# A change to a kernel

A Trainium2 kernel in raw Bass. Each change is traced through the code before it is run; then its result is given, and at the end why.

## The inputs

From the reference program:

~~~python
D_MODEL = 1024
BATCH = 1
SEQ = 128
DEPTH = 2
DEC_BATCH = 1
DEC_SEQ = 512
PAST_LEN = 128
GRID_W = 64
ROPE_THETA = 10000.0
EPS = 1e-6
Q_BLOCK = 128
N_BRANCH = 4
BRANCH_W = D_MODEL // 4
GDN_HEADS = 4
GDN_DK = BRANCH_W // GDN_HEADS
GDN_DV = BRANCH_W // GDN_HEADS
GDN_CHUNK = 64
CONV_K = 5
DIFF_HEADS = 4
DIFF_DV = BRANCH_W // DIFF_HEADS
DIFF_DQK = DIFF_DV // 2
SGU_GROUPS = 4
SGU_DIM = BRANCH_W // SGU_GROUPS
SPATIAL_CHUNK = 128
GQA_HEADS = 4
GQA_KV_HEADS = 2
GQA_DH = BRANCH_W // GQA_HEADS
N_GROUPS = 4
EXPERTS_PER_GROUP = 4
N_EXPERTS = N_GROUPS * EXPERTS_PER_GROUP
TOP_K_INNER = 2
D_EXPERT = D_MODEL // 4
IN_COLS = sum(IN_WIDTHS)
kernel_name = 'hybrid_diffusion_prefix_trunk'
~~~

The reference program's inputs, by name, type and shape:

~~~text
x_prompt: float32 [1, 128, 1024]
x_sample: float32 [1, 512, 1024]
state_gdn: float32 [1, 2, 2, 4, 64, 64]
cache_diff_k: float32 [1, 2, 128, 4, 64]
cache_diff_v: float32 [1, 2, 128, 4, 64]
cache_gqa_k: float32 [1, 2, 128, 2, 64]
cache_gqa_v: float32 [1, 2, 128, 2, 64]
c: float32 [1, 1024]
c_ctx: float32 [1024]
ada_w: float32 [2, 1024, 6144]
ada_b: float32 [2, 6144]
norm1: float32 [2, 1024]
norm2: float32 [2, 1024]
w_in: float32 [2, 1024, 6928]
gdn_conv: float32 [2, 5, 768]
gdn_a_log: float32 [2, 2, 4]
gdn_dt_bias: float32 [2, 2, 4]
gdn_norm: float32 [2, 64]
diff_lambda: float32 [2, 4, 32]
diff_norm: float32 [2, 64]
sgu_norm: float32 [2, 256]
sgu_ws: float32 [2, 4, 128, 128]
sgu_b: float32 [2, 4, 128]
gqa_qnorm: float32 [2, 64]
gqa_knorm: float32 [2, 64]
w_branch: float32 [2, 4, 256, 1024]
w_out: float32 [2, 1024, 1024]
moe_wg: float32 [2, 1024, 4]
moe_bg: float32 [2, 4]
moe_we: float32 [2, 1024, 16]
moe_be: float32 [2, 16]
moe_w1: float32 [2, 16, 1024, 256]
moe_w3: float32 [2, 16, 1024, 256]
moe_w2: float32 [2, 16, 256, 1024]
final_norm: float32 [1024]
~~~

## The kernel

This version passes the check below. Parts that the changes do not touch are left out, as marked.

~~~python
import math
from contextlib import ExitStack
import numpy as np
import concourse.bass as bass
from concourse import mybir
F32 = mybir.dt.float32
I32 = mybir.dt.int32
ALU = mybir.AluOpType
ACT = mybir.ActivationFunctionType
AX = mybir.AxisListType
P = 128
D = 1024
KD = D // P
DEPTH = 2
CTX, LAT = 128, 512
T = CTX + LAT
NT = T // P
EPS = 1e-6
GRID_W = 64
H = 4
DK = 64
# ... lines 22 to 26 left out
TOK_COLS = 2064
GATE_COL = QKV_COLS + TOK_COLS
C_GATE, C_AB, C_QB, C_KB, C_VB, C_U, C_V, C_QD, C_KD, C_VD = 0, 256, 272, 528, 784, 1040, 1296, 1552, 1808, 1936
NE, NG, EPG, FE = 16, 4, 4, 256
HS = 64
HU = 36
# ... lines 33 to 47 left out
    parts, at, where = [], 0, {}
# ... lines 49 to 74 left out
        ar, ac = row[:, None] * inv[None, :], col[:, None] * inv[None, :]
# ... lines 76 to 79 left out
    put("first", np.tile(4.0 - np.arange(4), (P, 1)))
# ... lines 81 to 94 left out
PTOK = MODB + 4 * D
MERGED = PTOK
OT = PTOK + NT * D
QPRE = PTOK + NT * TOK_COLS
OALL = QPRE + NQKV * CONV_IN
RING = OALL + NT * D
RING_WORDS = 12288
TMP = RING + RING_WORDS
ARENA = max(TMP + 2048, NS * 6144 + 6400)
class Own:
    def __init__(self, eng, sem):
        self.eng, self.sem, self.n = eng, sem, {}
    def tell(self, ins, sem):
        self.n[sem.name] = self.n.get(sem.name, 0) + 1
        ins.then_inc(sem, 1)
        self.eng.wait_ge(sem, self.n[sem.name])
    def link(self, ins):
        self.tell(ins, self.sem)
    def send(self, ins, sem):
        self.n[sem.name] = self.n.get(sem.name, 0) + 1
        ins.then_inc(sem, 1)
    def settle(self, sem):
        self.eng.wait_ge(sem, self.n[sem.name])
def build(nc, a, outs, where):
    ctx = ExitStack()
    ds = bass.ds
    with ctx:
# ... lines 122 to 128 left out
        slots = sb("slots", [P, NT * 2], I32)
        slot_cols = sb("slot_cols", [P, MT, 1], I32)
        slot_ids = slot_cols[:, :, :].rearrange("p j o -> p (j o)")
        wrow = sb("wrow", [P, HU + 1, 1], I32)
        slot_col = sb("slot_col", [P, NT * 2, 1], I32)
        psum = ctx.enter_context(nc.psum_tensor("psum", [P, 8, 512], F32))
        mod_rows = nc.dram_tensor("mod_rows", [DEPTH, 2, 6 * D], F32).ap()
# ... lines 136 to 138 left out
        decay_dram = nc.dram_tensor("decay_rows", [2 * H, LAT], F32).ap()
# ... lines 140 to 143 left out
        def ar(at, *shape):
            n = int(np.prod(shape))
            v = arena[:, at:at + n]
            if len(shape) == 2:
                v = v.rearrange("p (a b) -> p a b", b=shape[1])
            elif len(shape) == 3:
                v = v.rearrange("p (a b c) -> p a b c", b=shape[1], c=shape[2])
            return v
        def sm(at, *shape):
            n = int(np.prod(shape))
            v = small[:, at:at + n]
            if len(shape) == 2:
                v = v.rearrange("p (a b) -> p a b", b=shape[1])
            elif len(shape) == 3:
                v = v.rearrange("p (a b c) -> p a b c", b=shape[1], c=shape[2])
            return v
        def bank(i, n=1):
            return psum[:, i:i + n, :].rearrange("p a b -> p (a b)")
# ... lines 162 to 181 left out
        def bc(v, shape, axis):
            return v.unsqueeze(axis).broadcast_to([P, *shape])
        eps_col = sm(0, 1)
# ... lines 185 to 191 left out
        def load_ada_rows(eng, layer, i0, n, bias, norm, gain, sem):
            for c in range(4):
                q = slice(CT * c, CT * (c + 1))
                src = a["ada_b"][ds(layer, 1), i0 * D:(i0 + n) * D].rearrange("a (i c j) -> c (a i) j", i=n, c=4)[c]
                eng.dma_start(bias[q, :, :], src.partition_broadcast(CT)).then_inc(sem, 16)
                if norm:
                    src = a[norm][ds(layer, 1), :].rearrange("a (c j) -> c (a j)", c=4)[c]
                    eng.dma_start(gain[q, :], src.partition_broadcast(CT)).then_inc(sem, 16)
        def load_ada_half(sp, layer, i, kh, slot, sem):
            src = a["ada_w"][ds(layer, 1), kh * 512:(kh + 1) * 512, i * D:(i + 1) * D]
            sp.dma_start(slot, src.rearrange("a (k p) n -> p (a k) n", p=P)).then_inc(sem, 16)
# ... lines 203 to 216 left out
        def store_ada(sp, layer, i0, n, src, sem):
            dst = mod_rows[ds(layer, 1), :, i0 * D:(i0 + n) * D].rearrange("a s (i c j) -> s c (a i) j", i=n, c=4)
            for st in range(2):
                sp.dma_start(dst[st], src[st:P:CT, :, :]).then_inc(sem, 16)
# ... lines 221 to 226 left out
        def copy_cols(own, b, done):
            for i in range(2):
                src = psum[:, b, 2 * i * P:2 * (i + 1) * P].rearrange("p (w c s) -> p s c w", w=2, c=4)[:, 0:2]
                own.send(nc.vector.tensor_copy(mcol[:, 2 * i:2 * i + 2, :].rearrange("p s (c w) -> p s c w", c=4), src), done)
        def row_of(layer, st, at):
            return mod_rows[ds(layer, 1), st, at:at + D].rearrange("a n -> (a n)").partition_broadcast(P)
        N_NAMES = ("h_out gate_w w0 w1 w2 own_a own_v std xm nt_ps nt_done proj_ps evac_a evac_v aw rows_in mod_ps "
                   "row_done stored_mod ")
        X_NAMES = "f1 st0 st1 xt_ps xt_done h_ps sig hdn ht_ps ht_done y_ps y_v g2 fused "
        PN = sems("first", N_NAMES + "ctx_in lat_in ident_in consts_in cond_loaded sig cond_ready aw0 aw1 aw2 aw3 rows0_in mod0_ps row0_done "
                           "cols_ps cols")
        XN = sems("next", N_NAMES + X_NAMES)
        W = {n: ctx.enter_context(nc.semaphore(n)) for n in "gl_ps gl_done gw0 gw1 gs0 gs1 gs2".split()}
        XF = sems("last", X_NAMES + "gain own_a own_v std done out")
        G = sems("gdn", "conv_in tiny_in own_a own_v own_p conv sig silu sq ssq sqrt qkn tr_ps tr_done ab_abs "
# ... lines 242 to 252 stand in the diff
        ptok = ar(PTOK, NT, TOK_COLS)
        qpre = ar(QPRE, NQKV, CONV_IN)
        slotN = ada_slot(OALL)
        rowsN, biasN, gainN = ar(OALL + 4096, 3, 256), ar(MODB, 3, 256), ar(TMP + 2048, 256)
# ... lines 257 to 260 left out
        for n, (at, w) in enumerate(chunks):
# ... lines 262 to 269 left out
        HT = T // 2
# ... lines 271 to 284 left out
        def load_later_chunks(sp, S, layer):
# ... lines 286 to 296 left out
            sp.wait_ge(S["xm"], NT)
# ... lines 298 to 304 left out
        def evacuate(i, copy):
            n, kind, x0, x1, x2 = items[i]
            src = psum[:, 4 + i % 4, :]
# ... lines 308 to 312 left out
        def turn_tile(pe, S, t):
            pe.wait_ge(S["xm"], t + 1)
# ... lines 315 to 320 left out
        def project_all(pe, S, turned):
            def project(i, k0, k1):
                n, kind, x0, x1, x2 = items[i]
                first = i == 0 or items[i - 1][0] != n
# ... lines 325 to 371 left out
            own.tell(nc.vector.tensor_scalar(xm2[:, t % 2, :], h[:, t, :], rstd[:, t:t + 1], None, ALU.mult), S["xm"])
# ... lines 373 to 388 left out
        with nc.Block() as block:
            @block.sync
            def _(sp):
                sp.dma_start(ar(0, KD), a["c_ctx"].rearrange("(k p) -> p k", p=P),
                             allow_slow_non_contiguous=True).then_inc(PN["cond_loaded"], 16)
                sp.dma_start(ar(KD, KD), a["c"][0].rearrange("(k p) -> p k", p=P),
                             allow_slow_non_contiguous=True).then_inc(PN["cond_loaded"], 16)
# ... lines 396 to 463 left out
        def move_gates(sp, l, items):
            for i in items:
# ... lines 466 to 470 left out
                half = (part % 2) * HT
# ... lines 472 to 476 left out
        def gate_filler(pe, l, first):
            issued = [first]
            def fill(n):
                for _ in range(min(n, GITEMS * KD - issued[0])):
# ... lines 481 to 487 left out
                    f, half = (part // 2) * P, (part % 2) * HT
# ... lines 489 to 506 left out
        for l in range(DEPTH):
            qkv = ar(MODB, NQKV, CONV_OUT)
            o_all = ar(OALL, NT, D)
# ... lines 510 to 554 left out
            def half(x, s, which):
# ... lines 556 to 581 left out
            with nc.Block() as block:
                @block.sync
                def _(sp):
                    clear(sp, "first" if l == 0 else "next")
                    clear(sp, "gathers")
                    for k in range(CONV):
                        sp.dma_start(convw[:, k, :], a["gdn_conv"][ds(l, 1), k, :].rearrange("a (c p) -> p (a c)", p=P),
                                     allow_slow_non_contiguous=True).then_inc(G["conv_in"], 16)
# ... lines 590 to 791 left out
                def _(act):
# ... lines 793 to 803 left out
                    for c in range(4):
# ... lines 805 to 809 left out
                        own.tell(nc.scalar.activation(sig[:, c % 2, :], bank(2 * (c % 2), 2)[:, 0:CONV_OUT], ACT.Sqrt,
                                                      bias=eps64_col if c < 2 else eps_col,
                                                      scale=float(DK) if c < 2 else 1.0), G["sqrt"])
# ... lines 813 to 831 left out
                    def load_decays(step):
                        act.wait_ge(G["grow_out"], 16)
                        act.wait_ge(G["mm"], 2 * step)
                        for d, t in enumerate(tiles_of(step)):
                            rows = decay_dram[H * d:H * (d + 1), (t - 1) * P:t * P]
# ... lines 837 to 875 left out
                def _(v):
# ... lines 877 to 944 left out
                    for d in range(2):
                        for q in range(BW - 1):
                            r, rows = later(d, q)
# ... lines 948 to 1013 left out
                def _(g):
# ... lines 1015 to 1024 left out
                    g.wait_ge(G["tr_done"], NT)
# ... lines 1026 to 1059 left out
            vcb, vcd = ar(g0 + 5376, 256), ar(g0 + 5632, 128)
            kcb, kcd = ar(g0 + 5760, 256), ar(g0 + 6016, 128)
            E2 = [ar(g0 + 6144, 2, 640), ar(TMP, 2, 640)]
            PT = [ar(g0 + 7424, 5, P), ar(TMP + 1280, 5, P)]
            ws = ar(g0 + 8064, H, P)
            wsT = ar(g0 + 8576, H, P)
            vn = ar(g0 + 9088, NT, 256)
            qdn = ar(g0 + 10368, NT, 384)
            rt1 = ar(MODB, NT, 512)
            rt2 = ar(MODB + 2560, 512)
# ... lines 1070 to 1076 stand in the diff
            lsum, neglam = sm(664, 2), sm(666, 1)
            qss = sm(668, NT * 6)
            vss = sm(700, NT)
            bT = sm(706, H)
            mx, lsm, rl = sm(712, 2), sm(766, 2, 2), sm(740, 2, 4)
# ... lines 1082 to 1087 stand in the diff
            units = [(t, j, u) for t in range(NT) for j in HEADS for u in range(2 if j < H else 1)]
            att_items = [(t, j) for t in range(NT) for j in HEADS]
            NI = len(att_items)
            DIFF_DONE = att_items.index((NT - 1, H - 1)) + 1
            units_of = [[n for n, x in enumerate(units) if x[:2] == item] for item in att_items]
# ... lines 1093 to 1095 left out
            def load_branch(sp, i):
# ... lines 1097 to 1099 left out
                src = a["w_branch"][ds(l, 1), n, :, c * 512:(c + 1) * 512]
                if n < H - 1:
                    sp.dma_start(wbr[i % 4], src.rearrange("a (k p) n -> p (a k) n", p=P)).then_inc(wM[i % 4], 16)
                else:
                    for kv in range(2):
                        sp.dma_start(wbr[i % 4][kv * DK:(kv + 1) * DK], src[:, kv * P:(kv + 1) * P, :]
# ... lines 1106 to 1122 stand in the diff
                    sp.dma_start(bT, a["sgu_b"][ds(l, 1)].rearrange("a g p -> p (a g)"),
                                 allow_slow_non_contiguous=True).then_inc(B["in_b"], 16)
                    sp.dma_start(ws, a["sgu_ws"][ds(l, 1)].rearrange("a g p q -> p (a g) q")).then_inc(B["in_ws"], 16)
                    for dst, src in ((kcb, a["cache_diff_k"]), (vcb, a["cache_diff_v"]), (kcd, a["cache_gqa_k"]),
                                     (vcd, a["cache_gqa_v"])):
                        sp.dma_start(dst, src[0, ds(l, 1)].rearrange("a s h d -> (a s) (h d)")).then_inc(B["in_ws"], 16)
                    for dst, src in ((outs["dk"], ptok[:, 0, C_KB:C_KB + 256]), (outs["dv"], ptok[:, 0, C_VB:C_VB + 256]),
                                     (outs["gv"], ptok[:, 0, C_VD:C_VD + 128])):
                        sp.dma_start(dst[0, ds(l, 1)].rearrange("a s h d -> (a s) (h d)"), src).then_inc(B["ctx_out"], 16)
# ... lines 1132 to 1140 left out
                def _(pe):
# ... lines 1142 to 1147 left out
                    ins.then_inc(B["wt_ps"], 1)
                    fill(ATT_HEAD[1])
                    pe.wait_ge(B["wt_done"], 1)
                    pe.wait_ge(B["vn"], 1)
                    for g in range(H):
                        if g >= 2:
                            pe.wait_ge(B["z_done"], g - 1)
                        nc.tensor.matmul(psum[:, 2 + g % 2, 0:NT * DK], wsT[:, g, :],
                                         vn[:, :, g * DK:(g + 1) * DK], start=True, stop=True).then_inc(B["z_ps"], 1)
                    for i, t in enumerate((0, None, 1, 2, 3, 4)):
# ... lines 1158 to 1160 left out
                        if i >= 1:
                            pe.wait_ge(B["tr_done"], i)
# ... lines 1163 to 1175 left out
                    pe.wait_ge(B["tr_done"], 6)
                    pe.wait_ge(B["z_done"], H)
                    def scores(i):
# ... lines 1179 to 1183 left out
                        nk = P if units[pair[0]][0] == 0 else 5 * P
                        for k0 in range(0, nk, 512):
                            k1 = min(k0 + 512, nk)
                            for n in pair:
# ... lines 1188 to 1195 left out
                                ins = nc.tensor.matmul(bank(2 * (n % 2), 2)[:, k0:k1], qk[base:base + w, chunk, qcol:qcol + P],
                                                       qk[base:base + w, kchunk, kcol + k0:kcol + k1], start=True, stop=True)
                                if k1 == nk:
                                    ins.then_inc(B["sc_ps"], 1)
                    def turn_p(i):
                        t, j = att_items[i]
                        pe.wait_ge(B["comb"], i + 1)
                        if i:
                            pe.wait_ge(B["pt_done"], i)
                            pe.wait_ge(B["o_done"], outs_of(i))
                        for k in range(1 if t == 0 else 5):
                            ins = tr(bank(4, 2)[:, k * P:(k + 1) * P], E2[i % 2][:, 0, k * P:(k + 1) * P], ident)
                        ins.then_inc(B["pt_ps"], 1)
                    def values(i):
                        t, j = att_items[i]
                        nkt = 1 if t == 0 else 5
                        pe.wait_ge(B["pt_done"], i + 1)
                        if i:
                            pe.wait_ge(B["o_done"], outs_of(i))
# ... lines 1215 to 1229 stand in the diff
                        if i + 1 < NI:
# ... lines 1231 to 1238 stand in the diff
                    fill(GITEMS * KD)
                @block.scalar
                def _(act):
                    own = Own(act, B["own_a"])
                    evac = gate_evacuator(act, own, l, GDN_ITEMS)
                    own.tell(nc.scalar.activation(osq, o_all[:, :, 0:256], ACT.Square), B["osq"])
                    evac(GDN_FILL // KD)
                    act.wait_ge(B["oreduced"], 1)
                    own.tell(nc.scalar.activation(oss, oss, ACT.Sqrt, bias=eps_col, scale=1.0 / DK), B["ostd"])
# ... lines 1248 to 1254 left out
                    act.wait_ge(B["wt_ps"], 1)
# ... lines 1256 to 1271 left out
                    act.wait_ge(B["lam_e"], 1)
                    own.tell(nc.scalar.activation(lsum, lsum, ACT.Exp), B["lam"])
                    evac(ATT_PRE // KD)
                    def exps(i):
                        for u, n in enumerate(units_of[i]):
                            nk = P if units[n][0] == 0 else 5 * P
                            act.wait_ge(B["mx"], n + 1)
                            if i >= 2:
                                act.wait_ge(B["pt_ps"], i - 1)
                                act.wait_ge(B["rl"], i - 1)
                            own.send(nc.scalar.activation(E2[i % 2][:, u, 0:nk], bank(2 * (n % 2), 2)[:, 0:nk], ACT.Exp,
                                                          bias=mx[:, n % 2:n % 2 + 1], accum_out=lsm[:, i % 2, u:u + 1]),
                                     B["e"])
                    exps(0)
                    for i, (t, j) in enumerate(att_items):
                        nk = P if t == 0 else 5 * P
                        if i + 1 < len(att_items):
                            exps(i + 1)
# ... lines 1290 to 1301 stand in the diff
                    own = Own(v, B["own_v"])
                    vec = nc.vector
                    v.wait_ge(B["osq"], 1)
                    own.tell(vec.tensor_reduce(oss, osq.rearrange("p t (h d) -> p (t h) d", h=H), AX.X, ALU.add), B["oreduced"])
                    v.wait_ge(B["sq"], 1)
                    own.tell(vec.tensor_reduce(qss, rt1[:, :, 0:384].rearrange("p t (h d) -> p t h d", h=6), AX.X, ALU.add),
                             B["rstd_in"])
                    own.link(vec.tensor_tensor(vn, ptok[:, :, C_V:C_V + 256], ptok[:, :, C_V:C_V + 256], ALU.mult))
# ... lines 1310 to 1316 stand in the diff
                        xq = ptok[:, t, C_QD:C_QD + 256].rearrange("p (a c d) -> p a c d", a=2, c=2)
                        oq_ = qdn[:, t, 0:256].rearrange("p (c a d) -> p a c d", a=2, c=2)
                        own.link(vec.tensor_tensor(oq_, xq, qg.unsqueeze(1).unsqueeze(1).broadcast_to([P, 2, 2, DK]),
                                                   ALU.mult))
                        own.tell(vec.tensor_tensor(qdn[:, t, 256:384].rearrange("p (h d) -> p h d", h=2), x[:, 4:6, :],
                                                   bc(kg, [2, DK], 1), ALU.mult), B["qd_ready"])
# ... lines 1323 to 1334 left out
                    own.tell(vec.tensor_reduce(lsum, lprod, AX.X, ALU.add), B["lam_e"])
                    for g in range(H):
                        v.wait_ge(B["z_ps"], g + 1)
                        own.tell(vec.scalar_tensor_tensor(
                            o_all[:, :, 512 + g * DK:512 + (g + 1) * DK],
                            psum[:, 2 + g % 2, 0:NT * DK].rearrange("p (t d) -> p t d", t=NT), bT[:, g:g + 1],
                            ptok[:, :, C_U + g * DK:C_U + (g + 1) * DK], ALU.add, ALU.mult), B["z_done"])
# ... lines 1342 to 1348 stand in the diff
                            v.wait_ge(B["sc_ps"], n + 1)
                            if n >= 2:
                                v.wait_ge(B["e"], n - 1)
                            own.send(vec.tensor_reduce(mx[:, n % 2:n % 2 + 1], bank(2 * (n % 2), 2)[:, 0:nk], AX.X,
                                                       ALU.max, negate=True), B["mx"])
                    def combine(i):
                        t, j = att_items[i]
                        nk = P if t == 0 else 5 * P
                        v.wait_ge(B["e"], units_of[i][-1] + 1)
                        if i >= 2:
                            v.wait_ge(B["o_done"], outs_of(i - 1))
                        r, sums, E_ = rl[:, i % 2, :], lsm[:, i % 2, :], E2[i % 2]
                        if j < H:
# ... lines 1362 to 1396 stand in the diff
                    for i in range(NI + 1):
                        if i + 1 < NI:
# ... lines 1399 to 1418 stand in the diff
                    gt = nc.gpsimd.tensor_tensor
                    own.tell(gt(rt1[:, :, 0:384], ptok[:, :, C_QD:C_QD + 384], ptok[:, :, C_QD:C_QD + 384], ALU.mult), B["sq"])
                    g.wait_ge(B["rstd_in"], 1)
                    for t in range(1, NT):
                        for heads, d, x, co, si in ((16, 32, ptok[:, t, C_QB:C_QB + 512], cb, sb_),
# ... lines 1424 to 1444 left out
            oT = ar(OT, KD, T)
# ... lines 1446 to 1472 left out
            sel1, sel2, assign = sm(360, NT, 16), sm(440, NT, 16), sm(520, NT + 1, 16)
# ... lines 1474 to 1505 left out
            def load_up(u, parts=(0, 1)):
                at = HU if u == 0 and l + 1 == DEPTH else unit_of(u)
                for i in parts:
                    rows = (w1r, w3r)[i]
# ... lines 1510 to 1531 left out
            def merge_sync(sp):
# ... lines 1533 to 1541 left out
                def load_out(half):
                    src = a["w_out"][ds(l, 1), half * 512:(half + 1) * 512, :]
# ... lines 1544 to 1549 left out
                def load_first_expert():
                    sp.wait_ge(M["out_ps"], 2 * NT)
                    for i, name in enumerate(("moe_w1", "moe_w3")):
                        sp.dma_start(wup[0][:, i * 2048:(i + 1) * 2048].rearrange("p (k n) -> p k n", k=KD),
                                     a[name][ds(l, 1), 0, :, :].rearrange("a (p k) n -> p (a k) n", p=P))\
                          .then_inc(M["early"], 16)
                def store_tokens(t):
                    sp.wait_ge(M["xm"], t + 1)
                    sp.dma_start(tok_rows[t * P:(t + 1) * P, :], xm5[:, t, :]).then_inc(M["stored"], 16)
# ... lines 1559 to 1572 left out
                sp.wait_ge(M["tr_done"], NT)
# ... lines 1574 to 1578 left out
                sp.dma_start(lrow, a["layer_consts"][ds(l, 1), :, 2:3].rearrange("a p c -> p (a c)"),
                             allow_slow_non_contiguous=True).then_inc(M["w_in"], 16)
                sp.dma_start(wge[:, :, 0:4], a["moe_wg"][ds(l, 1)].rearrange("a (k p) n -> p (a k) n", p=P)).then_inc(M["w_in"], 16)
                sp.dma_start(wge[:, :, 4:20], a["moe_we"][ds(l, 1)].rearrange("a (k p) n -> p (a k) n", p=P)).then_inc(M["w_in"], 16)
                sp.dma_start(bge[:, 0:4], a["moe_bg"][ds(l, 1)].rearrange("a n -> (a n)").partition_broadcast(P)).then_inc(M["w_in"], 16)
                sp.dma_start(bge[:, 4:20], a["moe_be"][ds(l, 1)].rearrange("a n -> (a n)").partition_broadcast(P)).then_inc(M["w_in"], 16)
                for dst, at in ((scale_f, 4 * D), (shift_f, 3 * D)):
                    for st in range(2):
                        src = mod_rows[ds(l, 1), st, at:at + D].rearrange("a (k p) -> p (a k)", p=P)
                        sp.dma_start(dst[:, st, :], src, allow_slow_non_contiguous=True).then_inc(M["w_in"], 16)
# ... lines 1589 to 1613 left out
                sp.wait_ge(M["stored"], 16 * NT)
            def experts_sync(sp):
# ... lines 1616 to 1626 left out
                if last:
                    for t in range(NT):
                        sp.wait_ge(X["done"], t + 1)
                        dst = outs["y_prompt"][0] if t == 0 else outs["y_sample"][0, (t - 1) * P:t * P, :]
                        sp.dma_start(dst, fout[:, t, :]).then_inc(X["out"], 16)
# ... lines 1632 to 1635 left out
                    load_chunk(sp, X, l + 1, 2)
                    sp.wait_ge(X["fused"], NT)
                    load_later_chunks(sp, X, l + 1)
            def merge_tensor(pe):
# ... lines 1640 to 1647 stand in the diff
                    n, c, f, half = gparts[i]
# ... lines 1649 to 1656 stand in the diff
                        ins = nc.tensor.matmul(psum[:, 4 + i % 4, 0:HT], wbr[slot][:, k, f * P:(f + 1) * P],
                                               oT[:, 2 * n + k, half * HT:(half + 1) * HT], start=(k == 0), stop=(k == 1))
                    ins.then_inc(M["up_ps"], 1)
                def output(i):
# ... lines 1661 to 1663 left out
                    for k in range(KD):
                        if i == 0 and k % 4 == 0:
                            pe.wait_ge(M["sum"], len(gparts) - 4 * PARTS if k == 0 else len(gparts))
# ... lines 1667 to 1669 left out
                def turn_h(t):
                    pe.wait_ge(M["h_new"], 2 * t + 2)
                    if t >= 1:
                        pe.wait_ge(M["ht_done"], t)
# ... lines 1674 to 1676 left out
                def logits(t):
                    pe.wait_ge(M["ht_done"], t + 1)
# ... lines 1679 to 1682 left out
                    ins.then_inc(M["lg_ps"], 1)
# ... lines 1684 to 1694 left out
                pe.wait_ge(M["tr_done"], NT)
# ... lines 1696 to 1713 left out
                pe.wait_ge(M["assign"], 1)
                totals = psum[:, 0, 0:(NT + 1) * 16]
                nc.tensor.matmul(totals, c_("before"), assign.rearrange("p t e -> p (t e)"), start=True, stop=False)
# ... lines 1717 to 1720 left out
                ins.then_inc(M["rank_ps"], 1)
# ... lines 1722 to 1724 left out
                pe.wait_ge(M["one_hot"], 1)
# ... lines 1726 to 1730 left out
                ins.then_inc(M["map_ps"], 1)
# ... lines 1732 to 1735 left out
            def experts_tensor(pe):
# ... lines 1737 to 1744 left out
                def up(j):
# ... lines 1746 to 1749 left out
                    if j >= 2:
                        pe.wait_ge(X["ht_done"], j - 1)
# ... lines 1752 to 1764 left out
                def down(j):
                    pe.wait_ge(X["ht_done"], j + 1)
# ... lines 1767 to 1789 left out
                        turn_hidden(j)
                if not last:
                    project_all(pe, X, 0)
            def merge_scalar(act):
# ... lines 1794 to 1802 stand in the diff
                    act.wait_ge(lM[j % 3], 16 * (j // 3 + 1))
                    if i >= 2:
                        act.wait_ge(M["prod"], i - 1)
                    own.send(nc.scalar.activation(sg[:, i % 2, :], lgt[j % 3][:, f, half * HT:(half + 1) * HT],
                                                  ACT.Sigmoid), M["sig"])
                act.wait_ge(M["up_ps"], len(gparts))
                for t in range(NT):
                    act.wait_ge(M["h_new"], 2 * t + 2)
                    own.link(nc.scalar.activation(junk2, h[:, t, :], ACT.Square, accum_out=ss[:, t:t + 1]))
                    own.tell(nc.scalar.activation(rstd[:, t:t + 1], ss[:, t:t + 1], ACT.Sqrt, bias=eps_col,
                                                  scale=1.0 / D), M["std"])
                    if t < NT - 1:
                        act.wait_ge(M["ht_ps"], t + 1)
                        if t >= 2:
                            act.wait_ge(M["lg_ps"], t - 1)
                        own.tell(nc.scalar.activation(hT2[t % 2].rearrange("p k t -> p (k t)"), bank(2, 2), ACT.Copy),
                                 M["ht_done"])
                act.wait_ge(M["e_in"], 1)
                own.tell(nc.scalar.activation(m4, m4, ACT.Exp), M["e_out"])
                act.wait_ge(M["e2_in"], 1)
                own.tell(nc.scalar.activation(ee, ee, ACT.Exp), M["e2_out"])
            def experts_scalar(act):
                def evac_x(j):
# ... lines 1826 to 1828 left out
                    nc.scalar.activation(xgT[:, j % 2, :], bank(0, 2), ACT.Copy).then_inc(X["xt_done"], 1)
# ... lines 1830 to 1833 left out
                for j in range(MT + 1):
# ... lines 1835 to 1843 left out
                    if j < MT:
# ... lines 1845 to 1847 left out
                        nc.scalar.activation(hT, psum[:, 2 + j % 2, 0:256], ACT.Copy)\
                            .then_inc(X["ht_done"], 1)
# ... lines 1850 to 1882 left out
                        copy_turned(act, own, X, t - 1)
                    copy_turned(act, own, X, NT - 1)
                    copy_even(act, own, X)
# ... lines 1886 to 1893 stand in the diff
                    if i >= 2:
                        v.wait_ge(M["sum"], i - 1)
                    own.send(vec.tensor_tensor(pr[:, i % 2, 0:HT], sg[:, i % 2, :], psum[:, 4 + i % 4, 0:HT],
                                               ALU.mult), M["prod"])
                link(vec.memset(assign[:, NT, :], 0.0))
                v.wait_ge(M["g1"], 32)
                v.wait_ge(M["h_in"], 16)
                v.wait_ge(M["sum"], len(gparts))
# ... lines 1902 to 1927 left out
                v.wait_ge(M["lg_ps"], NT - 1)
# ... lines 1929 to 1933 left out
                own.tell(vec.tensor_copy(hT2[(NT - 1) % 2].rearrange("p k t -> p (k t)"), bank(2, 2)), M["ht_done"])
                scale_rows(NT - 1)
                v.wait_ge(M["lg_ps"], NT)
                scaled_logits(NT - 1)
                first = bc(c_("first"), [NT, 4], 1)
# ... lines 1939 to 1949 left out
                own.tell(vec.tensor_tensor(m4, gl, bc(gmax, [NT, 4], 2), ALU.subtract), M["e_in"])
# ... lines 1951 to 1957 left out
                own.tell(vec.tensor_tensor(assign[:, 0:NT, :], sel1, sel2, ALU.add), M["assign"])
                own.tell(vec.tensor_tensor(ee, v2, v1, ALU.subtract), M["e2_in"])
                shift_rows(NT - 1)
                v.wait_ge(M["e_out"], 1)
                link(vec.tensor_reduce(gsum, m4, AX.X, ALU.add))
                v.wait_ge(M["rank_ps"], 1)
# ... lines 1964 to 1978 left out
                own.tell(vec.tensor_copy(wrow[:, 0:HU, 0], texp), M["wrow"])
# ... lines 1980 to 2000 left out
                    own.tell(vec.tensor_copy(wrow[:, HU:, 0], first_up), M["wrow"])
# ... lines 2002 to 2008 left out
                own.tell(vec.tensor_copy(slot_ids, psum[:, 1, 0:MT]), M["slots"])
# ... lines 2010 to 2070 left out
            def merge_gpsimd(g):
                own = Own(g, M["own_p"])
                for i, (n, c, f, half) in enumerate(gparts):
                    g.wait_ge(M["prod"], i + 1)
                    dst = mT[:, 4 * c + f, half * HT:(half + 1) * HT]
                    if n == 0:
                        own.send(nc.gpsimd.tensor_copy(dst, pr[:, i % 2, 0:HT]), M["sum"])
                    else:
                        g.wait_ge(M["sum"], i - PARTS + 1)
                        own.send(nc.gpsimd.tensor_tensor(dst, dst, pr[:, i % 2, 0:HT], ALU.add), M["sum"])
# ... lines 2081 to 2165 left out
def kernel(**inputs):
# ... lines 2167 to 2172 left out
    given.update(consts=table, layer_consts=layer, ids=ids)
# ... lines 2174 to 2176 left out
    outs = {name: nc.dram_tensor(f"out_{name}", shape, F32, kind="ExternalOutput").ap() for name, shape in _OUTS}
# ... lines 2178 to 2180 left out
~~~

## The check

Each version is built for the chip and then run in the instruction-level simulator with its race detector on. The run must end, and the outputs must be finite and agree with the reference within bounds. A version can fail by a data race, a semaphore race, a deadlock, NaN or inf, wrong values, a read of memory that it has not written, or a refusal by the build. The simulator fills memory that was never written with NaN and refuses most reads of bytes that still belong to an earlier tile.

## Change 1, to the kernel above

~~~diff
--- before.py
+++ after.py
@@ -242,11 +242,11 @@
                         "ab_exp la gcol_ps gcols gexps g_ps kk_ps kq_ps gsub dt bt mm bs t_ps t_done u_ps x_new xt_half xt_new "
                         "xt0 x0_ps x0 g16_ps kk16_ps kk16 e16_in e16_out d16 lb_ps x16 picks ksqs_ps r_new y_ps y_done my_ps o_done kd st_ps s_new s_in s_out zero osig gt_ps gt_done grow_out dec_in")
         B = sems("att", "in_b in_ws osq oreduced ostd own_a own_v own_p sq rstd_in rstd qd_ready roped tr_ps tr_done ctx_out sc_ps "
-                        "qstd mx e comb rl pt_ps pt_done o_ps o_done wt_ps wt_done vn z_ps z_done lam_e lam ssd sstd "
+                        "qstd mx e comb rl pt_ps pt_done o_ps o_done wt_ps wt_done vn z_ps z_done sqr head_ps head_in lam_e lam ssd sstd "
                         "vss")
         M = sems("merge", "lg0 lg1 lg2 h_in wo g1 wa0 wa1 wa2 wa3 own_a own_v own_p tr_ps tr_done sig up_ps prod sum "
                           "out_ps gprod w_in scaled modb aw0 aw1 aw2 aw3 rows_in mod_ps row_done stored_mod cols_ps cols h_new std ht_ps "
-                          "ht_done lg_ps gqa_in early xm stored e_in e_out e2_in e2_out assign rank_ps wrow one_hot map_ps slots")
+                          "ht_done lg_ps turned_in early xm stored e_in e_out e2_in e2_out assign rank_ps wrow one_hot map_ps slots")
         modb = ar(MODB, 4, D)
         xt = ar(XT, KD, T)
         xm2 = ar(TMP, 2, D)
@@ -1070,7 +1070,7 @@
             cb, sb_ = (c_(f"{x}_b").rearrange("p (t d) -> p t d", d=32) for x in ("cos", "sin"))
             cd, sd = (c_(f"{x}_d").rearrange("p (t d) -> p t d", d=64) for x in ("cos", "sin"))
             qg, kg = sm(20, DK), sm(84, DK)
-            dng, sgn = sm(148, DK), sm(212, 256)
+            sgn = sm(212, 256)
             lamp = sm(468, 4, 32)
             lamc = sm(596, 2)
             lprod = sm(600, 2, 32)
@@ -1082,6 +1082,7 @@
             dss = sm(720, NT * H)
             SC_B = 32 ** -0.5
             osq, oss, gng = ar(QPRE, NT, 256), ar(QPRE + 1280, NT * H), ar(QPRE + 1300, DK)
+            by_head, squares, dcol = ar(QPRE + 1364, P), ar(QPRE + 1492, P), ar(QPRE + 1620, 1)
             ATT_HEAD = (3 * KD, 3 * KD, 3, 7)
             ATT_PRE = GDN_FILL + ATT_HEAD[0] + ATT_HEAD[1] + 5 * ATT_HEAD[2] + ATT_HEAD[3]
             HEADS = (0, 1, 2, 3, 4, 6, 5, 7)
@@ -1106,17 +1107,20 @@
                                      .rearrange("a (k d) n -> d (a k) n", d=DK)).then_inc(wM[i % 4], 16)
             scored_with = [[n, n + 1] if n % 2 == 0 else [] for n in (us[0] for us in units_of)]
             item_fill = [0 if i >= NI else 3 if att_items[i][0] == 0 else 4 for i in range(NI + 1)]
-            o_ps = psum[:, 5, P:P + DK]
             o2_ps = psum[:, 5, 2 * P:3 * P]
-            closes = [j < H or n % 2 == 1 for n, (t, j) in enumerate(att_items)]
-            outs_of = lambda n: sum(closes[:n])
+            head_ps = psum[:, 5, 3 * P:4 * P]
+            sums_at = [i + 2 for i, (t, j) in enumerate(att_items) if j in (1, 3)]
+            outs_of = lambda n: n // 2
             with nc.Block() as block:
                 @block.sync
                 def _(sp):
                     clear(sp, "gdn")
-                    for dst, src in ((qg, a["gqa_qnorm"]), (kg, a["gqa_knorm"]), (dng, a["diff_norm"]), (sgn, a["sgu_norm"]),
+                    for dst, src in ((qg, a["gqa_qnorm"]), (kg, a["gqa_knorm"]), (sgn, a["sgu_norm"]),
                                      (gng, a["gdn_norm"])):
                         sp.dma_start(dst, src[ds(l, 1)].rearrange("a d -> (a d)").partition_broadcast(P)).then_inc(B["in_b"], 16)
+                    for half in range(2):
+                        sp.dma_start(dcol[half * DK:(half + 1) * DK, :], a["diff_norm"][ds(l, 1)].rearrange("a d -> d a"),
+                                     allow_slow_non_contiguous=True).then_inc(B["in_b"], 16)
                     sp.dma_start(sm(468, 128), a["diff_lambda"][ds(l, 1)].rearrange("a i d -> (a i d)")
                                  .partition_broadcast(P)).then_inc(B["in_b"], 16)
                     sp.dma_start(lamc, a["layer_consts"][ds(l, 1), :, 0:2].rearrange("a p c -> p (a c)")).then_inc(B["in_b"], 16)
@@ -1215,15 +1219,19 @@
                         for k in range(nkt):
                             start, stop = k == 0, k == nkt - 1
                             if j < H:
-                                val = (vcb if t and k == 0 else ptok[:, k, C_VB:C_VB + 256])[:, j * DK:(j + 1) * DK]
-                                ins = nc.tensor.matmul(o_ps, PT[i % 2][:, k, :], val, start=start, stop=stop)
+                                val = (vcb if t and k == 0 else ptok[:, k, C_VB:C_VB + 256])[:, (j - 1) * DK:(j + 1) * DK]
                             else:
                                 val = vcd if t and k == 0 else ptok[:, k, C_VD:C_VD + 128]
-                                for kv in range(2):
-                                    rows = slice(kv * DK, (kv + 1) * DK)
-                                    ins = nc.tensor.matmul(o2_ps[rows, :], val[:, rows], PT[(i - 1 + kv) % 2][:, k, :],
-                                                           start=start, stop=stop)
+                            for first in range(2):
+                                rows = slice(first * DK, (first + 1) * DK)
+                                ins = nc.tensor.matmul(o2_ps[rows, :], val[:, rows], PT[(i - 1 + first) % 2][:, k, :],
+                                                       start=start, stop=stop)
                         ins.then_inc(B["o_ps"], 1)
+                    def head_sums(n):
+                        pe.wait_ge(B["sqr"], n + 1)
+                        if n:
+                            pe.wait_ge(B["head_in"], n)
+                        nc.tensor.matmul(head_ps, by_head, squares, start=True, stop=True).then_inc(B["head_ps"], 1)
                     scores(0)
                     fill(ATT_HEAD[3])
                     for i in range(NI + 1):
@@ -1231,8 +1239,10 @@
                             scores(i + 1)
                         ahead = 2 if i and i + 1 < NI and not scored_with[i + 1] else 0
                         fill(ahead)
-                        if i and closes[i - 1]:
+                        if i and i % 2 == 0:
                             values(i - 1)
+                        if i in sums_at:
+                            head_sums(sums_at.index(i))
                         fill(item_fill[i] - ahead)
                         if i < NI:
                             turn_p(i)
@@ -1290,12 +1300,12 @@
                         evac((ATT_PRE + sum(item_fill[:i])) // KD)
                         act.wait_ge(B["pt_ps"], i + 1)
                         if i >= 2:
-                            act.wait_ge(B["o_ps"], outs_of(i - 1 if closes[i - 2] else i))
+                            act.wait_ge(B["o_ps"], outs_of(i))
                         own.send(nc.scalar.activation(PT[i % 2][:, 0:nk // P, :].rearrange("p a b -> p (a b)"),
                                                       bank(4, 2)[:, 0:nk], ACT.Copy), B["pt_done"])
-                        if i == DIFF_DONE + 1:
+                        if i == DIFF_DONE + 2:
                             act.wait_ge(B["ssd"], 1)
-                            own.tell(nc.scalar.activation(dss, dss, ACT.Sqrt, bias=eps_col, scale=1.0 / DK), B["sstd"])
+                            own.tell(nc.scalar.activation(vn, vn, ACT.Sqrt, bias=eps_col, scale=1.0 / DK), B["sstd"])
                     evac(GITEMS)
                 @block.vector
                 def _(v):
@@ -1310,7 +1320,7 @@
                     own.tell(vec.tensor_reduce(vss, vn, AX.X, ALU.add), B["vss"])
                     v.wait_ge(B["qstd"], 1)
                     own.link(vec.reciprocal(qss, qss))
-                    v.wait_ge(B["in_b"], 16 * 8)
+                    v.wait_ge(B["in_b"], 16 * 9)
                     def scale_qd(t):
                         x = ptok[:, t, C_QD:C_QD + 384].rearrange("p (h d) -> p h d", h=6)
                         own.link(vec.tensor_tensor(x, x, bc(qss[:, t * 6:(t + 1) * 6], [6, DK], 2), ALU.mult))
@@ -1342,7 +1352,11 @@
                     v.wait_ge(B["lam"], 1)
                     own.link(vec.tensor_tensor(neglam, lsum[:, 1:2], lsum[:, 0:1], ALU.subtract))
                     own.link(vec.tensor_tensor(neglam, neglam, lamc[:, 0:1], ALU.subtract))
-                    own.link(vec.tensor_scalar(dng, dng, lamc[:, 1:2], None, ALU.mult))
+                    own.link(vec.tensor_tensor(dcol, dcol, lamc[:, 1:2], ALU.mult))
+                    own.link(vec.memset(by_head, 0.0))
+                    for half in range(2):
+                        rows = slice(half * DK, (half + 1) * DK)
+                        own.link(vec.memset(by_head[rows, rows], 1.0))
                     def maxima(i):
                         for n in units_of[i]:
                             nk = P if units[n][0] == 0 else 5 * P
@@ -1362,35 +1376,31 @@
                             own.link(vec.reciprocal(r[:, 0:2], sums))
                             own.tell(vec.scalar_tensor_tensor(r[:, 2:3], sums[:, 0:1], r[:, 1:2], neglam,
                                                               ALU.mult, ALU.mult), B["rl"])
-                            own.send(vec.scalar_tensor_tensor(E_[:, 0, 0:nk], E_[:, 1, 0:nk], r[:, 2:3], E_[:, 0, 0:nk],
-                                                              ALU.mult, ALU.add), B["comb"])
+                            own.link(vec.scalar_tensor_tensor(E_[:, 0, 0:nk], E_[:, 1, 0:nk], r[:, 2:3], E_[:, 0, 0:nk],
+                                                              ALU.mult, ALU.add))
                         else:
                             own.tell(vec.reciprocal(r[:, 0:1], sums[:, 0:1]), B["rl"])
-                            own.send(vec.tensor_scalar(E_[:, 0, 0:nk], E_[:, 0, 0:nk], r[:, 0:1], None, ALU.mult), B["comb"])
+                        own.send(vec.tensor_scalar(E_[:, 0, 0:nk], E_[:, 0, 0:nk], r[:, 0:1], None, ALU.mult), B["comb"])
                     def outputs(i):
                         t, j = att_items[i]
                         v.wait_ge(B["o_ps"], outs_of(i + 1))
+                        at = 256 + P * (j // 2) if j < H else 768 + P * HEADS[H::2].index(j - 2)
+                        own.tell(vec.tensor_copy(o_all[:, t, at:at + P], o2_ps), B["o_done"])
                         if j < H:
-                            at = 256 + j * DK
-                            own.send(vec.tensor_scalar(o_all[:, t, at:at + DK], o_ps, rl[:, i % 2, 0:1],
-                                                       None, ALU.mult), B["o_done"])
-                        else:
-                            at = 768 + P * HEADS[H::2].index(j - 2)
-                            own.send(vec.tensor_copy(o_all[:, t, at:at + P], o2_ps), B["o_done"])
+                            n = sums_at.index(i + 2)
+                            if n:
+                                v.wait_ge(B["head_ps"], n)
+                            own.send(vec.tensor_tensor(squares, o_all[:, t, at:at + P], o_all[:, t, at:at + P], ALU.mult),
+                                     B["sqr"])
+                    def take_sums(n):
+                        v.wait_ge(B["head_ps"], n + 1)
+                        own.tell(vec.tensor_copy(vn[:, n // 2, (n % 2) * P:(n % 2 + 1) * P], head_ps), B["head_in"])
                     def normalize_a(t):
                         x = o_all[:, t, 0:256]
                         hd = x.rearrange("p (h d) -> p h d", h=H)
                         own.link(vec.tensor_tensor(hd, hd, bc(oss[:, t * H:(t + 1) * H], [H, DK], 2), ALU.mult))
                         own.link(vec.tensor_tensor(hd, hd, bc(gng, [H, DK], 1), ALU.mult))
                         own.link(vec.tensor_tensor(x, x, ptok[:, t, C_GATE:C_GATE + 256], ALU.mult))
-                    def square_b():
-                        own.settle(B["o_done"])
-                        own.link(vec.tensor_tensor(vn, o_all[:, :, 256:512], o_all[:, :, 256:512], ALU.mult))
-                        own.tell(vec.tensor_reduce(dss, vn.rearrange("p t (h d) -> p (t h) d", h=H), AX.X, ALU.add), B["ssd"])
-                    def normalize_b(t):
-                        x = o_all[:, t, 256:512].rearrange("p (h d) -> p h d", h=H)
-                        own.link(vec.tensor_tensor(x, x, bc(dss[:, t * H:(t + 1) * H], [H, DK], 2), ALU.mult))
-                        own.link(vec.tensor_tensor(x, x, bc(dng, [H, DK], 1), ALU.mult))
                     v.wait_ge(B["ostd"], 1)
                     own.link(vec.reciprocal(oss, oss))
                     maxima(0)
@@ -1399,20 +1409,18 @@
                             maxima(i + 1)
                         if i < NI:
                             combine(i)
-                        if i and closes[i - 1]:
+                        if i and i % 2 == 0:
                             outputs(i - 1)
+                        if i in sums_at:
+                            take_sums(sums_at.index(i))
                         if i % 4 == 2 and 10 <= i < 10 + 4 * NT:
                             normalize_a((i - 10) // 4)
-                        if i == DIFF_DONE:
-                            square_b()
-                        if i == DIFF_DONE + 2:
-                            v.wait_ge(B["sstd"], 1)
-                            own.link(vec.reciprocal(dss, dss))
-                            normalize_b(0)
-                            normalize_b(1)
-                        if i == DIFF_DONE + 3:
-                            for t in range(2, NT):
-                                normalize_b(t)
+                        if i == sums_at[-1]:
+                            own.tell(vec.memset(rl[:, 0, 3:4], 0.0), B["ssd"])
+                    v.wait_ge(B["sstd"], 1)
+                    own.link(vec.reciprocal(vn, vn))
+                    own.link(vec.scalar_tensor_tensor(o_all[:, :, 256:512], o_all[:, :, 256:512], dcol, vn,
+                                                      ALU.mult, ALU.mult))
                 @block.gpsimd
                 def _(g):
                     own = Own(g, B["own_p"])
@@ -1640,8 +1648,8 @@
                 def turn(t):
                     if t >= 2:
                         pe.wait_ge(M["tr_done"], t - 1)
-                    for k in range(KD - 2):
-                        ins = nc.tensor.transpose(bank(2 * (t % 2), 2)[:, k * P:(k + 1) * P],
+                    for n, k in enumerate((0, 1, 4, 5)):
+                        ins = nc.tensor.transpose(psum[:, t % 2, n * P:(n + 1) * P],
                                                   o_all[:, t, k * P:(k + 1) * P], ident)
                     ins.then_inc(M["tr_ps"], 1)
                 def branch_up(i):
@@ -1649,8 +1657,8 @@
                     slot = (i // PARTS) % 4
                     if i % PARTS == 0:
                         pe.wait_ge(wM[slot], (32 if n == H - 1 else 16) * (i // PARTS // 4 + 1))
-                        if n == H - 1:
-                            pe.wait_ge(M["gqa_in"], 1)
+                        if n % 2 == 1:
+                            pe.wait_ge(M["turned_in"], n // 2 + 1)
                     if i >= 4:
                         pe.wait_ge(M["prod"], i - 3)
                     for k in range(2):
@@ -1794,9 +1802,9 @@
                 own = Own(act, M["own_a"])
                 for t in range(NT):
                     act.wait_ge(M["tr_ps"], t + 1)
-                    own.tell(nc.scalar.activation(oT[:, 0:KD - 2, t * P:(t + 1) * P],
-                                                  bank(2 * (t % 2), 2)[:, 0:(KD - 2) * P]
-                                                  .rearrange("p (k t) -> p k t", k=KD - 2), ACT.Copy), M["tr_done"])
+                    own.tell(nc.scalar.activation(oT.rearrange("p (b k) t -> p b k t", b=H)[:, 0::2, :, t * P:(t + 1) * P],
+                                                  psum[:, t % 2, :].rearrange("p (b k t) -> p b k t", b=2, k=2), ACT.Copy),
+                             M["tr_done"])
                 own.link(nc.scalar.activation(ss[:, 0:1], eps_col, ACT.Sigmoid))
                 for i, (n, c, f, half) in enumerate(gparts):
                     j = i // PARTS
@@ -1886,8 +1894,10 @@
             def merge_vector(v):
                 own = Own(v, M["own_v"])
                 vec, link = nc.vector, own.link
-                own.send(vec.tensor_copy(oT[:, KD - 2:, :].rearrange("p k (t q) -> p t k q", t=NT),
-                                         o_all[:, :, 768:].rearrange("p t (k q) -> p t k q", k=2)), M["gqa_in"])
+                for n in (1, 3):
+                    own.send(vec.tensor_copy(oT[:, 2 * n:2 * n + 2, :].rearrange("p k (t q) -> p t k q", t=NT),
+                                             o_all[:, :, 256 * n:256 * (n + 1)].rearrange("p t (k q) -> p t k q", k=2)),
+                             M["turned_in"])
                 for i in range(len(gparts)):
                     v.wait_ge(M["sig"], i + 1)
                     v.wait_ge(M["up_ps"], i + 1)
~~~

### Trace

Step 1. Hunks.
- Sems: B gains `sqr`, `head_ps`, `head_in`; M renames `gqa_in` to `turned_in`.
- `dng` goes; `by_head`, `squares`, `dcol` appear at QPRE+1364, +1492, +1620.
- `o_ps` goes; `head_ps = psum[:, 5, 3 * P:4 * P]` comes; `sums_at` and `outs_of = n // 2` come.
- Sync: two half-column loads of `diff_norm`.
- Tensor: `values` now gives diff pairs transposed in `o2_ps`; `head_sums` is added.
- Scalar: the wait on `o_ps`; Sqrt over `vn` at DIFF_DONE + 2.
- Vector: `in_b` 16 * 9; `by_head` built; `combine` scales; `outputs` copies and squares; `take_sums`; final normalization.
- Merge: four transposes per tile; oT planes 0, 1, 4, 5 by ACT, 2, 3, 6, 7 by DVE.

Step 2. Loads. `in_b`: 4 norms, 2 dcol halves, lambda, lamc and bT make 9, so 16 * 9 covers all of them. dcol is loaded by partition halves 0-63 and 64-127, then multiplied by `lamc[:, 1:2]`, both [P, 1]. The names end at QPRE+1621, past gng's end at 1364 without overlap. Other tenants of QPRE are partly in left-out lines.

Step 3. Items. HEADS is 0,1,2,3,4,6,5,7, so item indices 8t..8t+7 pair as (even, odd). `values(i - 1)` runs at even i on an odd item. For item 1 (j=1), `val` takes columns 0:128; first=0 uses PT[0] (item 0, head 0), first=1 uses PT[1] (item 1, head 1). The pairing is right. The two groups interleave in bank 5 but write partitions 0-63 and 64-127. The Trainium skill's PSUM page makes a zero region bank × quadrant, so neither start flag clears the other group's bits.

Step 4. PT reuse. ACT at i waits `outs_of(i)`: i=2 waits 1 (values(1), items 0 and 1); i=3 waits 1; i=38 waits 19. Each covers the last reader of that PT slot. PE reaches values(i-1) at iteration i before turn_p(i), so there is no cycle.

Step 5. Arithmetic. `combine` forms E0 + E1·(sum0·r1·neglam), then multiplies by r0; formerly r0 was applied on output. In the transposed layout r0 must go on before, and it does, behind `own.link`. `by_head` has ones in the two 64×64 blocks, so `head_ps` holds each head's sum replicated over its 64 rows. vn is [P, NT, 256], slot n//2, half n%2; sqrt(sum/64+eps), reciprocal, then o·dcol·vn. Values agree.

Step 6. New handshakes. sums_at = item + 2 for j in 1, 3: 3, 5, 11, 13, ..., 35, 37. outputs(1) at DVE i=2 sends sqr 1; PE i=3 head_sums(0) waits sqr 1; DVE i=3 take_sums(0) waits head_ps 1. outputs(3) at i=4 waits head_ps 1 before rewriting `squares`; head_sums(1) waits head_in 1. Last: item 35, i=37; `ssd` is raised at DVE i=37; ACT waits for it at i=38 (DIFF_DONE=36). No deadlock. The old vn reader was the z matmuls, and DVE has waited all four z_ps.

Step 7. Who else uses bank 5? `turn_p` writes `bank(4, 2)[:, k * P:(k + 1) * P]`; with t ≥ 1 there are five blocks, and k=4 lies in bank 5, columns 0:128. ACT's copy reads `bank(4, 2)[:, 0:nk]`, nk = 640, thus bank 5 too. The PSUM page requires guarding by bank × quadrant, not address: disjoint columns still collide. The `o2_ps` read is guarded: turn_p(i) waits `o_done` at `outs_of(i)`, and values waits `pt_done`. Does `head_ps` have like guards?

Step 8. Middle trip i=11 (n=2, t=1). PE at i=10: values(9), then turn_p(10), raising pt_ps 11. PE at i=11: scores(12), fill, head_sums(2) with waits `sqr` ≥ 3 and `head_in` ≥ 2, then fill and turn_p(11). sqr 3 comes from outputs(9), sent by DVE in its iteration 10 after o_done 5. ACT at i=10 waits pt_ps 11, then copies banks 4 and 5. That copy ends in pt_done 11, which head_sums does not await; PE's first wait on it is in turn_p(11), after head_sums. The waits of scores(12) are partly left out; exps(11) stands before the item 10 copy on ACT, so a wait on its `e` would not order the copy. So PE may write head_ps in bank 5 while ACT reads bank 5 in all four quadrants.

Step 9. The reader side, wholly in printed lines. DVE at i=11: maxima(12), combine(11) sends comb 12, then take_sums(2) waits head_ps 3 and reads `head_ps`. PE's turn_p(11) waits comb 12, pt_done 11 and `o_done` outs_of(11)=5, all reachable before take_sums(2) finishes; `head_in` 3 is awaited only by head_sums(3) at i=13. So the k=4 transpose writes bank 5 while DVE reads it. ACT's copy of item 11 then reads the bank against the same DVE read, also unordered. values(11) at i=12 awaits pt_done 12 and o_done 5, again not head_in. For t=0 at i=3, turn_p touches bank 4 only, but values(3) at i=4 waits pt_done 4 and o_done 1, none of which orders take_sums(0). The same pair of engines can meet there in bank 5.

Step 10. Remaining places. Merge: `turn` puts k = 0, 1, 4, 5 into bank t%2; the ACT view `[:, 0::2]` of the b axis takes b = 0 and 2, so planes 0, 1, 4, 5 match. Branch 1 waits turned_in 1, branch 3 waits 2, sent in that order by one engine. Bank t%2 reuse waits tr_done t-1. These close.

Step 11. Weighing. Values, counts and progress hold; nothing found points to deadlock or an unwritten read. The fault is the new `head_ps` tenant in bank 5, without an order against turn_p's and values' writes (take_sums side) or ACT's PT copy (head_sums side). The columns are disjoint, so an address-only detector would miss it; the check names PSUM bank conflicts as races. Forecast: the race detector stops on a bank 5 conflict.

Verdict before the run: it fails with a data race (chance of passing: 17 in 100).

### Result

The version failed with a data race.

~~~text
PsumBankConflict: PSUM bank conflict (core 0): PE WRITE(psum) and the earlier DVE READ(psum) both use PSUM bank 5, partitions 0-31, and nothing orders them: the earlier instruction is DVE instruction #463 and engine PE is only synchronized with DVE instructions through #462.
Prior Instruction I-5538 : DVE TensorCopy wait:S[b32]>=1 out=[dt.float32@arena_set+37632:[[43264, 128], [1, 128]]] in=[dt.float32@psum_set+2944:[[4096, 128], [1, 128]]]  update:S[b33]++1
Current Instruction I-4106 :  PE Matmult wait:S[b25]>=1 out=[dt.float32@psum_set+2816:[[4096, 64], [1, 128]]] in=[dt.float32@arena_set+35968:[[43264, 128], [1, 128]], dt.float32@arena_set+10128:[[43264, 128], [1, 64]]] start_tensor_calc=True stop_tensor_calc=True tile_size=(128, 64) tile_position=(0, 0) 
~~~

## Trying a fix

Step 9 found it: the DVE read at psum_set+2944 is take_sums(0) on head_ps, raising head_in (b33); the PE write at psum_set+2816 is values(3) on o2_ps, whose o_done wait (b25) reaches 1. Step 8's missing pt_done wait is mended as well.

~~~diff
--- before.py
+++ after.py
@@ -1230,4 +1230,5 @@
                     def head_sums(n):
                         pe.wait_ge(B["sqr"], n + 1)
+                        pe.wait_ge(B["pt_done"], sums_at[n])
                         if n:
                             pe.wait_ge(B["head_in"], n)
@@ -1245,4 +1246,6 @@
                             head_sums(sums_at.index(i))
                         fill(item_fill[i] - ahead)
+                        if i in sums_at:
+                            pe.wait_ge(B["head_in"], sums_at.index(i) + 1)
                         if i < NI:
                             turn_p(i)
~~~

head_sums now follows ACT's copy of item i-1, and turn_p(i) and everything after it follow take_sums. The new risk is a cycle: take_sums(n) needs combine(i) and head_ps, both reachable before turn_p(i), and pt_done i belongs to item i-1, so none appears. The last waits are pt_done 37 and head_in 10 at i=37. The remaining doubt is a second fault in the final vn pass or the merge block, which the run had not reached. Chance of passing: 85 in 100.

The patched version passed the check.

The run reports no further race, and the final `vn` pass and the merge block also pass; the patched version was not run on a chip. The patch cures the fault. It gives up the overlap of take_sums(n) with that trip's transposes. Its `pt_done` wait is unneeded at i=3 and i=5, where ACT copied only bank 4, and the older `head_in` wait in `head_sums` is now redundant. The `pt_done` hunk was not run alone.

## Why change 1 failed

The deciding rule is from the Trainium skill's PSUM page: two engines on one bank and quadrant need an order between them even at disjoint columns. An earlier wait on the reader's engine does not supply it: turn_p(3) awaits `comb` 4, which stops just before the copy of take_sums(0).

In the original kernel's attention loop, the `o_done` waits guarded the DVE reads of bank 5. The PSUM page says that an overlap on the chip raises `PSUM_COLLISION` and mostly corrupts the read.

The trace in hindsight. Step 9 decided it, with the pair values(3) and take_sums(0), and its rule from step 7 holds. One clause of step 11 is not borne out: the check as printed lists a data race but does not name PSUM bank conflicts; that such a conflict counts as one is shown only by the result.

Step 8's second fault, ACT's copy of item 10 against head_sums(2), was not shown by a run, and it leaned partly on left-out waits in scores(12). In the patched version head_sums(2) awaits `pt_done` 11. The turn_p(11) conflict of step 9 was not shown either; there turn_p(11) now follows a wait for `head_in` 3.

To carry over. When a new result is placed in a PSUM bank that other matmuls, transposes or copies already use, check that every access by another engine in that bank and quadrant is ordered, directly or through a chain of waits, before or after each new write and read there. A wait that reaches only an earlier instruction on the reader's engine does not order what follows after the new read.
